# A change to a kernel

A Trainium2 kernel in raw Bass. Each change is traced through the code before it is run; then its result is given, and at the end why.

## The inputs

From the reference program:

~~~python
D_MODEL = 1024
BATCH = 1
SEQ = 1024
DEPTH = 2
DEC_BATCH = 8
DEC_SEQ = 1
PAST_LEN = 256
PAGE_SIZE = 128
N_A_LAYERS = DEPTH // 2
N_B_LAYERS = DEPTH - N_A_LAYERS
GROUP_SIZE = 16
N_GROUPS = D_MODEL // GROUP_SIZE
STATE_DIM = 64
N_HEADS = 8
HEAD_DIM = D_MODEL // N_HEADS // 2
ROT_DIM = HEAD_DIM // 4
ROPE_THETA = 500000.0
D_FF = ((8 * D_MODEL // 3 + 255) // 256) * 256
Q_BLOCK = 128
EPS = 1e-5
NEG = -1e30
kernel_name = "yoco_s5_diffattn_step"
~~~

The reference program's inputs, by name, type and shape:

~~~text
x_prompt: float32 [1, 1024, 1024]
x_sample: float32 [8, 1, 1024]
cache_k: float32 [20, 128, 8, 2, 64]
cache_v: float32 [20, 128, 8, 128]
state_ssm_re: float32 [1, 8, 64, 64]
state_ssm_im: float32 [1, 8, 64, 64]
page_table: int32 [8, 2]
mix_norm: float32 [2, 1024]
ffn_norm: float32 [2, 1024]
kv_norm: float32 [1024]
final_norm: float32 [1024]
ssm_a_re: float32 [1, 64, 64]
ssm_a_im: float32 [1, 64, 64]
ssm_log_dt: float32 [1, 64]
ssm_b_re: float32 [1, 64, 64, 16]
ssm_b_im: float32 [1, 64, 64, 16]
ssm_c_re: float32 [1, 64, 16, 64]
ssm_c_im: float32 [1, 64, 16, 64]
ssm_d: float32 [1, 1024]
glu_w_a: float32 [1, 1024, 1024]
glu_w_b: float32 [1, 1024, 1024]
w_q: float32 [1, 1024, 1024]
w_k: float32 [1024, 1024]
w_v: float32 [1024, 1024]
lambda_q1: float32 [1, 64]
lambda_k1: float32 [1, 64]
lambda_q2: float32 [1, 64]
lambda_k2: float32 [1, 64]
subln: float32 [1, 128]
w_o: float32 [1, 1024, 1024]
ffn_w_gate: float32 [2, 1024, 2816]
ffn_w_up: float32 [2, 1024, 2816]
ffn_w_down: float32 [2, 2816, 1024]
~~~

## The kernel

This version passes the check below. Parts that the changes do not touch are left out, as marked.

~~~python
import math
from contextlib import ExitStack
import numpy as np
import concourse.bass as bass
from concourse import mybir
F32 = mybir.dt.float32
F32R = mybir.dt.float32r
BF16 = mybir.dt.bfloat16
I32 = mybir.dt.int32
ALU = mybir.AluOpType
ACT = mybir.ActivationFunctionType
AXX = mybir.AxisListType.X
ds = bass.ds
P = 128
DM = 1024
KT = DM // P
SEQ = 1024
NS = 8
T = SEQ + NS
NC = 3
CW = T // NC
TB = CW // 4
# ... lines 23 to 32 left out
NG = 64
ST = 64
L = 8
NB = SEQ // L
PAIRS = NG // 2
PARTS = 4
PP = PAIRS // PARTS
GP = NG // PARTS
KQ = KT // PARTS
NW = 9
NJ, NI = 16, 8
NN = NW + NJ + NI
BW = NS + NB
HW_ = NS + 1 + NB
UW = 2 * NS + NB
# ... lines 48 to 65 left out
def build(nc, d):
    ctx = ExitStack()
    with ctx:
        top = [((nc.sbuf_base + 31) // 32) * 32]
        def place(name, shape, dt, at=None):
            size = int(np.prod(shape[1:])) * (2 if dt == BF16 else 4)
            size = (size + 31) // 32 * 32
            if at is None:
                at = top[0]
                top[0] += size
                return nc.alloc_sbuf_tensor_at(name, shape, dt, offset=at)
            off = at[0]
            at[0] += size
            assert at[0] <= at[1], (name, at)
            return nc.alloc_sbuf_tensor_at(name, shape, dt, offset=off)
        def sem(name):
            return ctx.enter_context(nc.semaphore(name))
        X_AT = top[0]
        X = place("X", [P, KT, T], F32)
        RAW_AT = top[0]
# ... lines 86 to 97 left out
        std = place("std", [P, NC, 4], F32)
        rstd = place("rstd", [P, NC, 4], F32)
# ... lines 100 to 117 left out
        act_hi = place("act_hi", [P, KT, T], F32R)
        act_lo = place("act_lo", [P, KT, T], F32R)
        HID_AT = top[0]
        hid_hi = place("hid_hi", [P, 2, 2, T], F32R)
        hid_lo = place("hid_lo", [P, 2, 2, T], F32R)
# ... lines 123 to 125 left out
        sq = place("sq", [P, 3, CW], F32, misc)
        acc = place("acc", [P, NC, CW], F32, misc)
        tmp = place("tmp", [P, 4, CW], F32, misc)
        R = place("R", [P, T], F32, misc)
        gate = place("gate", [P, NC, CW], F32, misc)
        Z = nc.alloc_sbuf_tensor_at("Z", [P, KT, T], F32, offset=HID_AT)
        Y = nc.alloc_sbuf_tensor_at("Y", [P, KT, T], F32, offset=ACT_AT)
        rx = [X_AT, X_AT + KT * T * 4]
        sinT = place("sinT", [P, PAIRS, NN], F32, rx)
        cosT = place("cosT", [P, PAIRS, NW], F32, rx)
        W_p = [place(f"W_{n}", [P, PP, L, 16], F32, rx) for n in ("rr", "ii", "ri", "ir")]
        b_in = place("b_in", [P, 2, PAIRS, 16], F32, rx)
        c_in = place("c_in", [P, 2, PAIRS, 16], F32, rx)
        negid = place("negid", [P, P], F32, rx)
# ... lines 140 to 149 stand in the diff
        d32 = place("d32", [32, 2, PAIRS], F32, ra)
        delta = place("delta", [32, 16], F32, ra)
        gb = place("gb", [P, PAIRS, 16], F32, ra)
        stdb = place("stdb", [P, UW], F32, ra)
        Rb = place("Rb", [P, UW], F32, ra)
        decay = place("decay", [P, PAIRS, NW], F32, ra)
        A_re = place("A_re", [P, PAIRS, NW], F32, ra)
# ... lines 157 to 185 stand in the diff
        re_ = [HID_AT, MISC_AT]
        stage = place("stage", [P, 4, T], F32, re_)
        roped = place("roped", [P, 2, T], F32, re_)
        rtmp = gate[:].rearrange("p n t -> p (n t)")
        cosr = place("cosr", [P, T], F32, re_)
        sinr = place("sinr", [P, T], F32, re_)
        rf = [ACT_AT, HID_AT]
        kh = place("kh", [P, 2, SEQ], F32, rf)
        qz = place("qz", [P, 2, 2, SEQ], F32, rf)
        vT = nc.alloc_sbuf_tensor_at("vT", [P, 2, SEQ], F32, offset=RAW_AT)
        vtok = place("vtok", [P, 2, KT, P], F32, rf)
        prob = place("prob", [P, 2, 2, SEQ], F32, rf)
        wmix = place("wmix", [P, 2, SEQ], F32, rf)
        wT = place("wT", [P, 2, SEQ], F32, rf)
        junk = place("junk", [P, P], F32, rf)
        O = nc.alloc_sbuf_tensor_at("O", [P, NH, KT, P], F32, offset=HID_AT)
# ... lines 202 to 209 left out
        oS = nc.alloc_sbuf_tensor_at("oS", [P, NS, NH], F32, offset=HID_AT + NH * KT * P * 4)
        assert HID_AT + (NH * KT * P + NS * NH) * 4 <= MISC_AT
# ... lines 212 to 214 left out
        wpad = nc.alloc_sbuf_tensor_at("wpad", [P, NPG, NS, NH, NS], F32, offset=RAW_AT + 8192)
        vpg = nc.alloc_sbuf_tensor_at("vpg", [P, 4, DM], F32, offset=MISC_AT)
        pair = [ctx.enter_context(nc.psum_tensor(f"pair{i}", [P, 1024], F32)) for i in range(4)]
        bank = [pair[i // 2][:, (i % 2) * 512:(i % 2) * 512 + 512] for i in range(8)]
        const0_in, const_in, b_loaded = sem("const0_in"), sem("const_in"), sem("b_loaded")
        x_in = [sem(f"x_in{n}") for n in range(NC)]
        w_in = [sem(f"w_in{r}") for r in range(4)]
        w_split, w_used = sem("w_split"), sem("w_used")
        w_hi_done = sem("w_hi_done")
# ... lines 224 to 228 left out
        xb_in = [sem(f"xb_in{j}") for j in range(XCH)]
        nb_sq, nb_ss, nb_std = sem("nb_sq"), sem("nb_ss"), sem("nb_std")
        s5_act = sem("s5_act")
        s5_pad = sem("s5_pad")
        s5_small = sem("s5_small")
        s5_zero = sem("s5_zero")
        s5_w, s5_g = sem("s5_w"), sem("s5_g")
        s5_sum, s5_sin, s5_sq, s5_cb, s5_sb = (sem(x) for x in ("s5_sum", "s5_sin", "s5_sq", "s5_cb", "s5_sb"))
        s5_bb, s5_bp = sem("s5_bb"), sem("s5_bp")
        s5_t, s5_rt, s5_k, s5_kc = (sem(x) for x in ("s5_t", "s5_rt", "s5_k", "s5_kc"))
# ... lines 239 to 245 stand in the diff
        gu_ready, gu_silu, hid_tmp, hid_hi_s, hid_lo_s = (
            sem(x) for x in ("gu_ready", "gu_silu", "hid_tmp", "hid_hi_s", "hid_lo_s"))
        dn_ready, dn_added = sem("dn_ready"), sem("dn_added")
        kv_ready, kv_evicted, kv_roped = sem("kv_ready"), sem("kv_evicted"), sem("kv_roped")
        kv_out = [sem(f"kv_out{i}") for i in range(4)]
        rope_in, rope_out = sem("rope_in"), sem("rope_out")
        lam_done = sem("lam_done")
        hd_in = [sem(f"hd_in{i}") for i in range(2)]
        a_vt, a_v, a_s, a_max, a_exp, a_mix = (sem(x) for x in ("a_vt", "a_v", "a_s", "a_max", "a_exp", "a_mix"))
        a_r, a_tr, a_wt, a_o, a_oa, a_oc = (sem(x) for x in ("a_r", "a_tr", "a_wt", "a_o", "a_oa", "a_oc"))
# ... lines 256 to 275 left out
        def cs(n):
            return slice(n * CW, (n + 1) * CW)
# ... lines 278 to 301 left out
        def _(sp):
# ... lines 303 to 309 left out
            for j in range(XCH):
                g0 = (j % 2) * (GP // 2)
                sp.dma_start(ublk[j // 2][:, g0:g0 + GP // 2, :], d["x_b"][:, j * (GP // 2):(j + 1) * (GP // 2), :]
                             ).then_inc(xb_in[j], 16)
                if j == 0:
# ... lines 315 to 319 left out
                    const(h0[:], d["s_h0"])
            const(ones[:], d["c_ones"])
            const(gains[:], d["gains"])
            const(identb[:], d["c_identb"])
            const(maskb[:], d["c_maskb"])
            for j in range(4):
                const(lamv[:, j, :], d["lam"][j:j + 1, :].to_broadcast([P, HD]))
            const(gsub[:], d["subln"])
            const(sel[:], d["c_sel"])
            const(pairsel[:], d["c_pairsel"])
            const(evenodd[:], d["c_evenodd"])
# ... lines 331 to 345 stand in the diff
                for n in range(L):
                    for g2 in range(2):
                        sp.dma_start(TM[16 * n:16 * n + 16, :, g2, (L - 1 - n) * 16:P],
                                     Kc[16 * g2:16 * g2 + 16, :, 0:(n + 1) * 16]).then_inc(t_in, 16)
                if q == PARTS - 1:
                    sp.wait_ge(t_in, 256 * PARTS)
                    sp.wait_ge(s5_sb, PARTS)
# ... lines 353 to 372 stand in the diff
                        sp.wait_ge(w_split, b * 4 + (first + r - 3))
                        sp.dma_start(w_raw[:, r, :],
                                     d["w"][ds(b * 4 + (first + r), 1)].rearrange("o p n -> (o p) n")
                                     ).then_inc(w_in[r], 16)
            load_units(4, SEG1)
            for x in range(4):
                sp.wait_ge(kv_out[x], n_out[x])
            sp.wait_ge(rope_out, 64)
            sp.wait_ge(kv_evicted, 6 * 3 * KT // 2)
# ... lines 382 to 384 left out
            def load_head(h, par):
                for c in range(2):
                    rows = slice(64 * c, 64 * c + 64)
                    for dst, src in ((kh[rows, par, :], k_v), (qz[rows, par, c, :], q_v)):
                        sp.dma_start(dst,
                                     src[ds(h, 1), c, :, :, 0:SEQ].rearrange("o m j t -> (o m) j t")
                                     ).then_inc(hd_in[par], 16)
                sp.dma_start(vT[:, par, :], d["vt"][ds(h, 1), :, 0:SEQ].rearrange("o e t -> (o e) t")
# ... lines 393 to 433 left out
            for n in range(NC):
                sp.wait_ge(y_done, 8 * n + 8)
                sp.dma_start(d["y_t"].rearrange("(k p) t -> p k t", p=P)[:, :, cs(n)], Y[:, :, cs(n)]
                             ).then_inc(y_out, 16)
            sp.wait_ge(y_out, 16 * NC)
            sp.wait_ge(ssm_out, 32)
        @block.gpsimd
        def _(pool):
            g = nc.gpsimd
            def split(u, r, q, first):
                pool.wait_ge(w_in[r], q * 16 + 16)
                if not first:
                    pool.wait_ge(w_used, u - 2)
                    settle(pool)
                g.tensor_copy(w_hi[:, r, :], w_raw[:, r, :]).then_inc(w_hi_done, 1)
                pool.wait_ge(w_hi_done, u + 1)
                settle(pool)
                g.tensor_tensor(w_lo[:, r, :], w_raw[:, r, :], w_hi[:, r, :].bitcast(F32), ALU.subtract
                                ).then_inc(w_split, 1)
            def split_units(first, last):
                with pool.Fori(first // 4, last // 4) as b:
                    for r in range(4):
                        split(b * 4 + r, r, b, False)
# ... lines 457 to 464 stand in the diff
            split_units(4, SEG1)
            pool.wait_ge(kv_ready, 9 * KT // 2)
            pool.wait_ge(w_split, SEG1)
            g.memset(qz[64:P, :, 0, :], 0.0).then_inc(q_zero, 1)
            pool.wait_ge(q_zero, 1)
            g.memset(qz[0:64, :, 1, :], 0.0).then_inc(q_zero, 1)
            pool.wait_ge(q_zero, 2)
            with pool.Fori(0, NS // 2) as bb:
                for par in range(2):
# ... lines 474 to 486 left out
        def _(act):
            a = nc.scalar
            def square(v, i, k, n):
                if v or i >= 3:
                    act.wait_ge(nm_add, i + (24 * v - 2))
                a.activation(sq[:, n if v == 1 else i % 3, :], X[:, k, cs(n)], ACT.Square).then_inc(nm_sq, 1)
# ... lines 493 to 496 left out
            def row(v, n):
                act.wait_ge(nm_bc, 3 * v + n + 1)
                a.activation(R[:, cs(n)], bank[6][:, 0:CW], ACT.Copy).then_inc(nm_r, 1)
            def high(w, first, last):
                for i in range(first, last):
                    n, k = i // KT, i % KT
                    act.wait_ge(at_tmp, 24 * w + i + 1)
                    a.activation(act_hi[:, k, cs(n)], tmp[:, i % 4, :], ACT.Copy).then_inc(at_hi, 1)
# ... lines 505 to 523 left out
            a.activation(sinT[:, :, 0:NW], sinT[:, :, 0:NW], ACT.Sin, scale=SIN_SCALE)
            a.activation(cosT[:], cosT[:], ACT.Sin, scale=SIN_SCALE).then_inc(s5_act, 1)
            for j in range(XCH):
                g0 = (j % 2) * (GP // 2)
# ... lines 528 to 532 left out
                a.activation(sqb[:, j % 2], ublk[j // 2][:, g0:g0 + GP // 2, :], ACT.Square).then_inc(nb_sq, 1)
            act.wait_ge(nb_ss, XCH)
            a.activation(stdb[:], bank[6][:, 0:UW], ACT.Sqrt, scale=1.0 / DM, bias=eps_t[:]).then_inc(nb_std, 1)
            def tables(q):
                CB, SB = CBs[q % 2], SBs[q % 2]
                flat = [x[:].rearrange("p a i j -> p (a i j)") for x in (CB, SB, CBt)]
                act.wait_ge(s5_sum, q + 1)
# ... lines 540 to 549 left out
            def padded(q):
# ... lines 551 to 555 left out
                for g2 in range(2):
                    rows = slice(64 * g2, 64 * g2 + 64)
                    last = a.activation(bpad[rows, q % 2, :, :, g2, :], bbar[rows, q % 2, 0:2], ACT.Copy)
                last.then_inc(s5_bp, 1)
            def turned(q):
                if q:
                    act.wait_ge(s5_vs, q)
                for r in range(4):
                    act.wait_ge(s5_t, 4 * q + r + 1)
                    a.activation(RT[:, 2 * r:2 * r + 2, :, :].rearrange("p a c n -> p (a c n)"),
                                 bank[4 + r], ACT.Copy).then_inc(s5_rt, 1)
            def samples(q):
                act.wait_ge(s5_vs, q + 1)
                if q >= 2:
                    act.wait_ge(s5_h, 2 * (q - 1))
                a.activation(vsb[:, q % 2].rearrange("p a x b -> p (a x b)"), bank[7][:, 0:2 * PP * NS], ACT.Copy
                             ).then_inc(s5_vsc, 1)
            def kernel_out(q):
                if q:
                    act.wait_ge(t_in, 256 * q)
                for r in range(2):
# ... lines 577 to 586 stand in the diff
                                 ACT.Gelu_apprx_tanh).then_inc(s5_gelu, 1)
            padded(0)
            tables(0)
            turned(0)
# ... lines 591 to 612 stand in the diff
                act.wait_ge(gl_done, m * 3 + (GL0 + n + 1))
                act.wait_ge(nm_add, m * 3 + (24 + n - 2))
                settle(act)
                a.activation(sq[:, n, :], X[:, ds(m, 1), cs(n)].rearrange("p o t -> p (o t)"), ACT.Square
                             ).then_inc(nm_sq, 1)
            with act.Fori(0, KT - 1) as m:
                for n in range(NC):
                    glu(m, n)
            def ffn_gate(f, tile, base):
                t = tile % 2
                par = (tile // 2) % 2
                for n in range(NC):
                    i = base + (3 * tile + n)
                    act.wait_ge(gu_ready, i + 1)
                    a.activation(gate[:, n, :], bank[2 * n][:, 0:CW], ACT.Silu).then_inc(gu_silu, 1)
                    act.wait_ge(hid_tmp, i + 1)
                    a.activation(hid_hi[:, par, t, cs(n)], tmp[:, n, :], ACT.Copy).then_inc(hid_hi_s, 1)
# ... lines 630 to 660 left out
            for tt in range(3 * KT):
                if tt % 2 == 0:
# ... lines 663 to 667 left out
                    for n in range(NC):
                        act.wait_ge(kv_ready, 3 * p + n + 1)
                        for x in range(2):
                            a.activation(stage[:, slots[tt + x][0], cs(n)], bank[2 * n + x][:, 0:CW], ACT.Copy,
# ... lines 672 to 674 left out
                slot, rot = slots[tt]
                which, m = (d["kt"], d["vt"], d["qt"])[tt // KT], tt % KT
                if not rot:
                    act.wait_ge(kv_evicted, 6 * (tt // 2) + 6)
                    act.dma_start(which[m], stage[:, slot, :]).then_inc(kv_out[slot], 16)
                    seen[slot] += 16
# ... lines 681 to 685 left out
            a.activation(qrow[:].rearrange("b c m j -> b m c j"),
                         pair[3][0:NS, :].rearrange("b (m c j) -> b m c j", m=8, c=HC), ACT.Copy
# ... lines 688 to 690 left out
            def v_rows(h, par):
                act.wait_ge(a_vt, h + 1)
                a.activation(vtok[:, par].rearrange("p b e -> p (b e)"), pair[2][:], ACT.Copy).then_inc(a_v, 1)
            def evict(v, c):
# ... lines 695 to 698 left out
                a.activation(wT[:, c % 2, 0:n], pair[2][:, 0:n], ACT.Copy).then_inc(a_wt, 1)
# ... lines 700 to 720 left out
            def rms(first, last):
                act.wait_ge(a_oa, last + 1)
                a.activation(orst[:, first:last], oss[:, first:last], ACT.Sqrt, scale=1.0 / P, bias=eps_t[:]
# ... lines 724 to 735 left out
            def head_high(h):
                act.wait_ge(on_tr, h + 1)
                a.activation(act_hi[:, h, 0:SEQ], pair[h % 2][:], ACT.Copy, scale=gsub[:]).then_inc(on_hi, 1)
            head_high(0)
            act.wait_ge(d_w, 1)
            a.activation(wtok[:].rearrange("p a b -> p (a b)"), bank[5][:, 0:192], ACT.Copy).then_inc(d_wc, 1)
# ... lines 742 to 746 left out
            a.activation(orow, pair[2][0:NS, :], ACT.Copy).then_inc(d_row, 1)
# ... lines 748 to 751 left out
            a.activation(act_hi[:, :, SEQ:T].rearrange("p h b -> p b h"), oS[:], ACT.Copy).then_inc(d_hi, 1)
# ... lines 753 to 756 left out
            for p in range(KT // 2 - 1):
                for n in range(NC):
# ... lines 759 to 763 left out
        def _(dve):
# ... lines 765 to 767 left out
            def add_square(v, i, n, wait=None):
                dve.wait_ge(nm_sq, i + (24 * v + 1))
                if wait is not None:
                    dve.wait_ge(nm_add, wait)
                slot = n if v == 1 else i % 3
                tt(acc[:, n, :], acc[:, n, :], sq[:, slot, :], ALU.add).then_inc(nm_add, 1)
# ... lines 774 to 786 left out
            def scaled(out, k, n, g, sl=None, view=lambda x: x):
                cols = cs(n) if sl is None else sl
                return v_.scalar_tensor_tensor(out, view(X[:, k, cols]), gains[:, g, k:k + 1], view(R[:, cols]),
                                               ALU.mult, ALU.mult)
            def normalise(v, w, g, first, last):
                def low(i):
                    dve.wait_ge(at_hi, 24 * w + i + 1)
                    n, k = i // KT, i % KT
                    tt(act_lo[:, k, cs(n)], tmp[:, i % 4, :], act_hi[:, k, cs(n)].bitcast(F32), ALU.subtract
                       ).then_inc(at_lo, 1)
                for i in range(first, last):
# ... lines 798 to 818 left out
            def norm_after_down(f, v, normal):
# ... lines 820 to 823 left out
                for q in range(24):
                    dve.wait_ge(dn_ready, base + (q + 1))
                    x = X[:, q % 8, cs(q // 8)]
                    tt(x, x, bank[q % 6][:, 0:CW], ALU.add).then_inc(dn_added, 1)
# ... lines 828 to 856 left out
            S9, SN = [P, PAIRS, NW], [P, PAIRS, NN]
            tt(decay[:], bc(lam, 2, S9), bc(nvec[:, 0:NW], 1, S9), ALU.mult).then_inc(s5_small, 1)
# ... lines 859 to 874 left out
            c.step(v_.tensor_scalar(pl[:, :, 0:NW], ph[:, :, 0:NW], 0.25, None, ALU.add))
            c.step(v_.tensor_scalar(cw, pl[:, :, 0:NW], MAGIC, MAGIC, ALU.add, ALU.subtract))
            tt(cw, pl[:, :, 0:NW], cw, ALU.subtract).then_inc(s5_small, 1)
            dve.wait_ge(s5_act, 3)
            c.add(tt(A_re[:], decay[:], cosT[:], ALU.mult))
            c.add(tt(A_im[:], decay[:], sinT[:, :, 0:NW], ALU.mult))
            c.add(v_.scalar_tensor_tensor(A_ni[:], sinT[:, :, 0:NW], -1.0, decay[:], ALU.mult, ALU.mult))
# ... lines 882 to 896 left out
            W4, B3 = [P, PP, L, 16], [P, PP, 16]
            S4, G4 = [P, PP, NI, NJ], [P, PP, NW, 16]
            def angles(q):
                pr = slice(q * PP, q * PP + PP)
                if q >= 2:
                    dve.wait_ge(s5_h, 2 * (q - 1))
                tt(CBs[q % 2][:], bc(sinT[:, pr, NW + NJ:NN], 3, S4), bc(sinT[:, pr, NW:NW + NJ], 2, S4), ALU.add
                   ).then_inc(s5_sum, 1)
# ... lines 905 to 908 left out
            def powers(q):
                pr = slice(q * PP, q * PP + PP)
                G_re, G_im = G_r[q % 2], G_i[q % 2]
                if q >= 2:
                    dve.wait_ge(s5_y, 8 * (q - 1))
                c_r, c_i = (bc(c_in[:, x, pr, :], 2, G4) for x in range(2))
                ar, ai = (bc(x[:, pr, :], 3, G4) for x in (A_re, A_im))
                c.add(tt(G_re[:], c_r, ar, ALU.mult))
                c.step(tt(G_t[:], c_i, ai, ALU.mult))
                tt(G_re[:], G_re[:], G_t[:], ALU.subtract).then_inc(s5_g, 1)
                c.add(tt(G_im[:], c_r, bc(A_ni[:, pr, :], 3, G4), ALU.mult))
                dve.wait_ge(s5_g, 2 * q + 1)
                c.step(tt(G_t[:], c_i, ar, ALU.mult))
                tt(G_im[:], G_im[:], G_t[:], ALU.subtract).then_inc(s5_g, 1)
                dve.wait_ge(s5_g, 2 * q + 2)
            def weights(q):
                pr, bb = slice(q * PP, q * PP + PP), bbar[:, q % 2]
# ... lines 926 to 936 left out
                if q:
                    dve.wait_ge(s5_t, 4 * q)
                ar, ai = bc(A_re[:, pr, 0:L], 3, W4), bc(A_im[:, pr, 0:L], 3, W4)
# ... lines 940 to 943 left out
            def states(q):
                pr, Hq = slice(q * PP, q * PP + PP), H[q % 2]
                CB, SB = CBs[q % 2], SBs[q % 2]
                dve.wait_ge(s5_vsc, q + 1)
                for x in range(2):
                    tt(hs[:, x, pr, :], hs[:, x, pr, :], vsb[:, q % 2, :, x, :], ALU.add)
                if q >= 2:
                    dve.wait_ge(s5_y, 8 * (q - 1))
                for x in range(2):
                    v_.tensor_copy(Hq[:, x, :, 0:NS], h0[:, x, pr, :])
                    v_.memset(Hq[:, x, :, NS:NS + 1], 0.0)
                dve.wait_ge(s5_sb, q + 1)
                for m in range(2):
                    dve.wait_ge(s5_v, 2 * q + m + 1)
                    if q or m:
                        dve.wait_ge(s5_h, 2 * q + m)
                    am = slice(4 * m, 4 * m + 4)
# ... lines 961 to 970 left out
                    for pp in range(4 * m, 4 * m + 4):
                        for x in range(2):
                            row = Vp[:, x, pp, :]
                            c.add(v_.tensor_tensor_scan(row, decay[:, q * PP + pp, NW - 1:NW].to_broadcast([P, NB]),
# ... lines 975 to 977 left out
                    g0, g1 = Vp[:, 0, am, :], Vp[:, 1, am, :]
                    h_r, h_i = (Hq[:, x, am, NS + 1:HW_] for x in range(2))
                    c.add(tt(h_r, g0, cb, ALU.mult))
                    c.add(tt(tw[:, 0], g1, sb_, ALU.mult))
                    c.add(tt(h_i, g0, sb_, ALU.mult))
                    c.step(tt(tw[:, 1], g1, cb, ALU.mult))
                    c.add(tt(h_r, h_r, tw[:, 0], ALU.subtract))
                    tt(h_i, h_i, tw[:, 1], ALU.add).then_inc(s5_h, 1)
                dve.wait_ge(s5_h, 2 * q + 2)
                for x in range(2):
                    last = v_.tensor_copy(fin[:, x, pr, :], Hq[:, x, :, HW_ - 1:HW_])
                if q == PARTS - 1:
                    last.then_inc(s5_fin, 1)
            def inputs(q):
                tt(ublk[q][:], ublk[q][:], bc(Rb[:], 1, [P, GP, UW]), ALU.mult).then_inc(u_done, 1)
            dve.wait_ge(b_loaded, 48)
            c.add(tt(b_in[:], b_in[:], bc(gb[:], 1, [P, 2, PAIRS, 16]), ALU.mult))
# ... lines 995 to 1003 left out
            S8 = [P, PAIRS, NS]
            s8 = Vp[:].rearrange("p x a n -> p (x a n)")[:, 0:PAIRS * NS].rearrange("p (a n) -> p a n", n=NS)
            a1r, a1i = bc(A_re[:, :, 1], 2, S8), bc(A_im[:, :, 1], 2, S8)
            c.add(tt(hs[:, 0], a1r, h0[:, 0], ALU.mult))
            c.add(tt(s8, a1i, h0[:, 1], ALU.mult))
            c.step(tt(d32[:, 0], d32[:, 0], d32[:, 1], ALU.mult))
            c.step(tt(hs[:, 0], hs[:, 0], s8, ALU.subtract))
            c.add(tt(hs[:, 1], a1r, h0[:, 1], ALU.mult))
            c.add(tt(s8, a1i, h0[:, 0], ALU.mult))
            dve.wait_ge(s5_pad, 2)
            c.add(tt(dI[0:32], bc(delta[:], 1, [32, PAIRS, 16]), bc(d32[:, 0], 2, [32, PAIRS, 16]), ALU.mult))
            c.sync()
            tt(hs[:, 1], hs[:, 1], s8, ALU.add).then_inc(s5_small, 1)
# ... lines 1017 to 1019 left out
            for q in range(PARTS):
                states(q)
                if q + 1 < PARTS:
                    powers(q + 1)
                if q + 2 < PARTS:
                    weights(q + 2)
                    angles(q + 2)
                    inputs(q + 2)
                if q + 1 < PARTS:
                    sines(q + 1)
            lv = lamv[:].rearrange("p (a b) n -> p a b n", a=2)
            c.step(tt(lv[:, :, 0, :], lv[:, :, 0, :], lv[:, :, 1, :], ALU.mult))
            c.add(v_.tensor_scalar(gsub[:], gsub[:], 1.0 - LAM_INIT, None, ALU.mult))
# ... lines 1033 to 1038 stand in the diff
                tt(act_lo[:, k, SEQ:T], Z[:, k, SEQ:T], act_hi[:, k, SEQ:T].bitcast(F32), ALU.subtract
                   ).then_inc(z_lo, 1)
            def glu(m, n, last=False):
                dve.wait_ge(gl_sig, m * 3 + (n + 1))
                if last and n == 2:
                    dve.wait_ge(at_lo, KT)
                tt(tmp[:, n, :], bank[2 * n][:, 0:CW], gate[:, n, :], ALU.mult).then_inc(gl_mul, 1)
                dve.wait_ge(gl_mul, m * 3 + (n + 1))
                x = X[:, ds(m, 1), cs(n)].rearrange("p o t -> p (o t)")
                tt(x, x, tmp[:, n, :], ALU.add).then_inc(gl_done, 1)
# ... lines 1049 to 1051 left out
            for n in range(NC):
                dve.wait_ge(x_in[n], 16)
            with dve.Fori(0, KT - 1) as m:
                for n in range(NC):
                    glu(m, n)
            def hidden(tile, base):
                for n in range(NC):
# ... lines 1059 to 1062 left out
                    tt(tmp[:, n, :], gate[:, n, :], bank[2 * n + 1][:, 0:CW], ALU.mult).then_inc(hid_tmp, 1)
                    dve.wait_ge(hid_hi_s, i + 1)
                    h = (slice(None), (tile // 2) % 2, tile % 2, cs(n))
                    tt(hid_lo[h], tmp[:, n, :], hid_hi[h].bitcast(F32), ALU.subtract).then_inc(hid_lo_s, 1)
            def down(base):
                for q in range(24):
                    dve.wait_ge(dn_ready, base + (q + 1))
                    x = X[:, q % 8, cs(q // 8)]
                    tt(x, x, bank[(6 + q) % 8][:, 0:CW], ALU.add).then_inc(dn_added, 1)
            def ffn(f, v, normal):
                hidden(0, 66 * f)
                hidden(1, 66 * f)
                with dve.Fori(0, (NIT - 1) // 2) as b:
                    for half in range(2):
                        hidden(2 + 2 * half, b * 12 + 66 * f)
                        hidden(3 + 2 * half, b * 12 + 66 * f)
                        down(b * 48 + (24 * half + 264 * f))
                norm_after_down(f, v, normal)
            norm_after(1, 0, 2, lambda n: glu(KT - 1, n, True))
            ffn(0, 2, lambda first, last: normalise(2, 1, 4, first, last))
            for kvq_tile in range(3 * KT):
                if kvq_tile == 2 * KT - 2:
                    for n in range(NC):
# ... lines 1086 to 1089 left out
                slot = slots[kvq_tile][0]
                if slots[kvq_tile][1]:
                    if m == 0:
                        continue
                    x1, x2 = stage[:, slots[kvq_tile - 1][0], :], stage[:, slot, :]
# ... lines 1095 to 1102 left out
                    v_.tensor_copy(keep[:, 0:2, :], roped[:, :, SEQ:T]).then_inc(d_smp, 2)
                    v_.memset(dsc[:, 2:3], 0.0).then_inc(kv_roped, 1)
                else:
                    v_.tensor_copy(keep[:, m, :], stage[:, slot, SEQ:T]).then_inc(d_smp, 1)
# ... lines 1107 to 1170 left out
            def head_low(h):
                dve.wait_ge(on_hi, h + 1)
                v_.scalar_tensor_tensor(act_lo[:, h, 0:SEQ], pair[h % 2][:], gsub[:],
                                        act_hi[:, h, 0:SEQ].bitcast(F32), ALU.mult, ALU.subtract).then_inc(on_lo, 1)
# ... lines 1175 to 1198 left out
            tt(act_lo[:, :, SEQ:T].rearrange("p h b -> p b h"), oS[:],
               act_hi[:, :, SEQ:T].bitcast(F32).rearrange("p h b -> p b h"), ALU.subtract).then_inc(d_lo, 1)
            clear_sums(3)
            def out_pair(p, n):
                dve.wait_ge(op_ready, 3 * p + n + 1)
                for x in range(2):
                    o = X[:, 2 * p + x, cs(n)]
                    tt(o, o, bank[2 * n + x][:, 0:CW], ALU.add).then_inc(op_added, 1)
# ... lines 1207 to 1210 left out
            for p in range(KT // 2 - 1):
                for n in range(NC):
                    out_pair(p, n)
            norm_after(3, 3, 3, lambda n: out_pair(KT // 2 - 1, n))
            def final(first, last):
                for i in range(first, last):
                    n, k = i // KT, i % KT
                    dve.wait_ge(nm_r, 3 * 4 + n + 1)
                    scaled(Y[:, k, cs(n)], k, n, 5).then_inc(y_done, 1)
            ffn(1, 4, final)
        @block.tensor
        def _(pe):
# ... lines 1223 to 1231 left out
                              ones[:, 0:1], True, True)
                last.then_inc(nm_ss, 1)
            def spread(v, n):
                pe.wait_ge(nm_diag, 3 * v + n + 1)
                if v or n:
                    pe.wait_ge(nm_r, 3 * v + n)
                for j in range(4):
                    last = mm(bank[6][:, j * TB:(j + 1) * TB], ones[0:TB, :], diag[:, j, :], True, True)
                last.then_inc(nm_bc, 1)
            def norm_beside(v, items):
# ... lines 1242 to 1249 stand in the diff
                    if first and k == 0:
                        ins.then_inc(w_used, 1)
# ... lines 1252 to 1259 stand in the diff
                    beside[n, 0]()
                dense(bank[2 * n + 1][:, 0:CW], (u + 1) % 4, n, act_hi, act_lo).then_inc(ready, 1)
                if (n, 1) in beside:
                    beside[n, 1]()
            pe.wait_ge(const0_in, n_const[0])
            pe.wait_ge(const_in, n_const[1])
            for j in range(XCH):
                pe.wait_ge(nb_sq, j + 1)
                for g in range(GP // 2):
                    last = mm(bank[6][:, 0:UW], blk1[:], sqb[:, j % 2, g, :], j == 0 and g == 0,
                              j == XCH - 1 and g == GP // 2 - 1)
                last.then_inc(nb_ss, 1)
            def inputs(q):
# ... lines 1273 to 1278 left out
                if q >= 2:
                    pe.wait_ge(s5_gelu, 8 * (q - 1))
                for r in range(4):
# ... lines 1282 to 1286 left out
                    last.then_inc(s5_t, 1)
# ... lines 1288 to 1291 left out
                for m in range(2):
                    for pp in range(4):
                        for x in range(2):
                            for g2 in range(2):
                                pi = 4 * m + pp
                                last = mm(bank[2 * m + x][64 * g2:64 * g2 + 64, pp * NB:(pp + 1) * NB],
                                          RT[:, pi, x, 64 * g2:64 * g2 + 64], ublk[q][:, 2 * pi + g2, 2 * NS:UW],
                                          True, True)
                    last.then_inc(s5_v, 1)
                for pi in range(PP):
                    for x in range(2):
                        for g2 in range(2):
                            last = mm(bank[7][64 * g2:64 * g2 + 64, (2 * pi + x) * NS:(2 * pi + x + 1) * NS],
                                      RT[:, pi, x, 64 * g2:64 * g2 + 64], ublk[q][:, 2 * pi + g2, 0:NS], True, True)
                last.then_inc(s5_vs, 1)
            def kernels(q):
                G_re, G_im = G_r[q % 2], G_i[q % 2]
                pe.wait_ge(s5_g, 2 * q + 2)
# ... lines 1310 to 1312 left out
                for r in range(2):
                    if q:
                        pe.wait_ge(s5_gelu, 8 * (q - 1) + r + 5)
                    for x in range(4):
                        pi = 4 * r + x
                        out = bank[4 + r][0:32, x * P:(x + 1) * P]
                        mm(out, bpad[:, q % 2, 0, pi].rearrange("p g h -> p (g h)"),
                           G_re[:, pi, 0:L, :].rearrange("p n h -> p (n h)"), True, False)
                        mm(out[:, 0:16], ident[:, 0:32], dI[:, q * PP + pi, :], False, False)
                        last = mm(out, bpad[:, q % 2, 1, pi].rearrange("p g h -> p (g h)"),
                                  G_im[:, pi, 0:L, :].rearrange("p n h -> p (n h)"), False, True)
                    last.then_inc(s5_k, 1)
            def outputs_s5(q):
                G_re, G_im, Hq = G_r[q % 2], G_i[q % 2], H[q % 2]
                pe.wait_ge(t_in, 256 * q + 256)
                if q + 1 < PARTS:
                    pe.wait_ge(s5_vsc, q + 2)
                for it in range(4):
                    pe.wait_ge(s5_h, 2 * q + it // 2 + 1)
                    if it >= 2:
                        pe.wait_ge(s5_gelu, 8 * q + 2 * it - 2)
                    at = 4 + 2 * (it % 2)
                    for y in range(2):
                        pi = 2 * it + y
                        for Gx, x in ((G_re, 0), (G_im, 1)):
                            for g2 in range(2):
                                rows = slice(64 * g2, 64 * g2 + 64)
                                t_.matmul(bank[at + g2][:, y * BW:(y + 1) * BW],
                                          Gx[rows, pi, 1:NW, :].rearrange("p n h -> p (n h)"), Hq[rows, x, pi, 0:BW],
                                          start=y == 0 and x == 0, stop=False, skip_group_check=True)
                    for g2 in range(2):
                        for y in range(2):
                            pi = 2 * it + y
                            last = t_.matmul(bank[at + g2][:, y * BW:(y + 1) * BW], TM[:, pi, g2, :],
                                             ublk[q][:, 2 * pi + g2, NS:UW], start=False, stop=y == 1,
                                             skip_group_check=True)
                        last.then_inc(s5_y, 1)
            inputs(0)
            kernels(0)
            for q in range(PARTS):
                if q + 1 < PARTS:
                    inputs(q + 1)
# ... lines 1355 to 1366 stand in the diff
            glu(KT // 2 - 1, 0)
            last_chunks, first_chunks = norm_beside(1, (22, 23))
            glu(KT // 2 - 1, 1, last_chunks)
            def ffn(f, w, first_chunks, v):
                u0, hb, db = (U_FFN0, U_FFN1)[f], 66 * f, DN0 + 264 * f
                def gate_up(b, u, tile, spare, beside={}):
                    pe.wait_ge(w_split, b * 12 + (u + 2))
                    for n in range(NC):
                        if tile == 0:
# ... lines 1376 to 1378 left out
                        if spare is not None:
                            pe.wait_ge(dn_added, b * 48 + (db + spare(n)))
                        pair_of_units(n, u, gu_ready, beside)
                def down(b, u, i):
                    pe.wait_ge(w_split, b * 12 + (u + 2))
                    for q in range(24):
# ... lines 1385 to 1391 left out
                        down_tile(bank[(6 + q) % 8][:, 0:CW], u, i, q)
                def down_tile(out, u, i, q):
                    n, j = q // 8, q % 8
                    for t in range(2):
                        wh, wl = (x[:, (u + t) % 4, j * P:(j + 1) * P] for x in (w_hi, w_lo))
                        hh, hl = (x[:, i % 2, t, cs(n)] for x in (hid_hi, hid_lo))
# ... lines 1398 to 1405 left out
                def down_last(u, i):
                    pe.wait_ge(w_split, u + 2)
                    for q in range(24):
# ... lines 1409 to 1411 left out
                        down_tile(bank[q % 6][:, 0:CW], u, i, q)
# ... lines 1413 to 1422 left out
                for b in range((NIT - 1) // 2):
                    for half in range(2):
                        u = u0 + 4 + 6 * half
                        for t in range(2):
                            spare = (lambda n: 24 * half - 4 + 2 * n)
                            gate_up(b, u + 2 * t, 2 + 2 * half + t, spare if t == 0 else None)
                        down(b, u + 4, half)
                down_last(u0 + 4 + 60, NIT - 1)
            ffn(0, 0, first_chunks, 2)
            def projections(b, x, w=0, beside={}):
                pe.wait_ge(w_split, b * 4 + (U_KVQ + x + 2))
                for n in range(NC):
# ... lines 1435 to 1438 left out
                    pair_of_units(n, U_KVQ + x, kv_ready, beside)
# ... lines 1440 to 1553 left out
            for p in range(KT // 2):
                pe.wait_ge(w_split, U_O + 2 * p + 2)
                for n in range(NC):
                    pe.wait_ge(op_added, OP0 + 6 * (p - 1) + 2 * n + 2)
                    pair_of_units(n, U_O + 2 * p, op_ready, last_chunks if p == KT // 2 - 1 else {}, p > 0)
# ... lines 1559 to 1561 left out
def constants():
    f = np.float32
    nvec = np.concatenate([np.arange(NW), L * np.arange(NJ), L * NJ * np.arange(NI)]).astype(f)
    p = np.arange(P)
    inv = (f(500000.0) ** (-np.arange(0, ROT, 2, dtype=f) / f(ROT))).astype(f)
    pos = np.concatenate([np.arange(SEQ), np.full(NS, NPG * PAGE)]).astype(f)
# ... lines 1568 to 1604 left out
def kernel(x_prompt, x_sample, cache_k, cache_v, state_ssm_re, state_ssm_im, page_table,
# ... lines 1606 to 1613 left out
    def by_state(x):
        x = x.reshape((PAIRS, P) + x.shape[2:])
        return np.moveaxis(x, 1, 0)
    def by_pair(x):
        return x.reshape(PAIRS, 32).T
    def by_block(prompt, sample):
        rows = np.zeros((L, 16, NG, UW), np.float32)
        rows[0, :, :, 0:NS] = sample.reshape(NS, NG, 16).transpose(2, 1, 0)
        rows[L - 1, :, :, NS:2 * NS] = rows[0, :, :, 0:NS]
        rows[..., 2 * NS:] = prompt.reshape(NB, L, NG, 16)[:, ::-1].transpose(1, 3, 2, 0)
        return rows.reshape(P, NG, UW)
    are, aim, ldt = np_(ssm_a_re)[0], np_(ssm_a_im)[0], np_(ssm_log_dt)[0]
    arrays = {
        "x_t": np.concatenate([np_(x_prompt)[0].T, np_(x_sample)[:, 0].T], axis=1),
# ... lines 1628 to 1646 left out
    outs = {"kt": (KT, P, T), "vt": (KT, P, T), "y_t": (DM, T), "ssm_p": (P, 2, PAIRS, 1),
            "ssm_s": (P, 2, PAIRS, NS)}
    scratch = {"z": (DM, T), "qt": (KT, P, T), "qrow": (NS, DM)}
# ... lines 1650 to 1661 left out
    k = r["kt"].reshape(KT, NH, 2, 8, T).transpose(4, 1, 2, 0, 3).reshape(T, NH, 2, HD)
    v = r["vt"].transpose(2, 0, 1)
    y = r["y_t"].T
    def states(x, n):
        return x.reshape(P, PAIRS, n).transpose(2, 1, 0).reshape(1, n, NG, ST)
    sp_, ss = r["ssm_p"], r["ssm_s"]
    return (y[None, :SEQ], y[SEQ:, None], k[None, :SEQ], v[None, :SEQ], states(sp_[:, 0], 1), states(sp_[:, 1], 1),
            k[SEQ:, None], v[SEQ:, None], states(ss[:, 0], NS), states(ss[:, 1], NS))
~~~

## The check

Each version is built for the chip and then run in the instruction-level simulator with its race detector on. The run must end, and the outputs must be finite and agree with the reference within bounds. A version can fail by a data race, a semaphore race, a deadlock, NaN or inf, wrong values, a read of memory that it has not written, or a refusal by the build. The simulator fills memory that was never written with NaN and refuses most reads of bytes that still belong to an earlier tile.

## Change 1, to the kernel above

~~~diff
--- before.py
+++ after.py
@@ -140,10 +140,7 @@
         blk1 = place("blk1", [P, P], F32, rx)
         ra = [ACT_AT, HID_AT]
         a_in = place("a_in", [P, 3, PAIRS], F32, ra)
-        h0 = place("h0", [P, 2, PAIRS, NS], F32, ra)
-        hs = place("hs", [P, 2, PAIRS, NS], F32, ra)
         vsb = place("vsb", [P, 2, PP, 2, NS], F32, ra)
-        fin = place("fin", [P, 2, PAIRS, 1], F32, ra)
         one_t = place("one_t", [P, 1], F32, ra)
         nvec = place("nvec", [P, NN], F32, ra)
         sm = place("sm", [P, 16, PAIRS], F32, ra)
@@ -157,29 +154,36 @@
         A_im = place("A_im", [P, PAIRS, NW], F32, ra)
         A_ni = place("A_ni", [P, PAIRS, NW], F32, ra)
         bbar = place("bbar", [P, 2, 3, PP, 16], F32, ra)
-        H = [place(f"H{i}", [P, 2, PP, HW_], F32, ra) for i in range(2)]
-        ublk2 = place("ublk2", [P, GP, UW], F32, ra)
+        rw = [RAW_AT + 16384, RAW_AT + 3 * 16384]
+        H = [place(f"H{i}", [P, 2, PP, HW_], F32, x) for i, x in ((0, ra), (1, rw))]
+        ublk0 = place("ublk0", [P, GP, UW], F32, ra)
+        ublk1 = place("ublk1", [P, GP, UW], F32, ra)
         rb = [HID_AT, END]
         assert PP * 2 * P <= KQ * T
         RT = place("RT", [P, PP, 2, P], F32, rb)
+        rb[0] = HID_AT + KQ * T * 4
         sqb = nc.alloc_sbuf_tensor_at("sqb", [P, 2, GP // 2, UW], F32, offset=rb[0])
         Vp = place("Vp", [P, 2, PP, NB], F32, rb)
         tw = place("tw", [P, 2, 4, NB], F32, rb)
+        ublk2 = place("ublk2", [P, GP, UW], F32, rb)
+        zblk = place("zblk", [P, GP, BW], F32, rb)
         TM = place("TM", [P, PP, 2, P], F32, rb)
-        zblk = place("zblk", [P, GP, BW], F32, rb)
-        ublk3 = place("ublk3", [P, GP, UW], F32, rb)
         dI = place("dI", [P, PAIRS, 16], F32, rb)
         G_t = place("G_t", [P, PP, NW, 16], F32, rb)
-        rw = [RAW_AT + 16384, RAW_AT + 3 * 16384]
-        G_r = [place(f"G_re{i}", [P, PP, NW, 16], F32, x) for i, x in ((0, rw), (1, ra))]
-        G_i = [place(f"G_im{i}", [P, PP, NW, 16], F32, x) for i, x in ((0, rw), (1, ra))]
-        ublk = [place(f"ublk{i}", [P, GP, UW], F32, rw) for i in range(2)] + [ublk2, ublk3]
+        G_r = [place(f"G_re{i}", [P, PP, NW, 16], F32, x) for i, x in ((0, ra), (1, rw))]
+        G_i = [place(f"G_im{i}", [P, PP, NW, 16], F32, x) for i, x in ((0, ra), (1, rw))]
+        ublk = [ublk0, ublk1, ublk2, place("ublk3", [P, GP, UW], F32, rw)]
         bpad = place("bpad", [P, 2, 2, PP, 2, 16], F32, rw)
         rc = [RAW_AT, RAW_AT + 16384]
         Kc = place("Kc", [32, PP, P], F32, rc)
         CBt = place("CBt", [P, PP, NI, NJ], F32, rc)
         CBs = [place(f"CB{i}", [P, PP, NI, NJ], F32, x) for i, x in ((0, rc), (1, ra))]
         SBs = [place(f"SB{i}", [P, PP, NI, NJ], F32, x) for i, x in ((0, rc), (1, ra))]
+        rs = [HID_AT - 2 * 2048 - 256, HID_AT]
+        assert ra[0] <= rs[0]
+        h0 = place("h0", [P, 2, PAIRS, NS], F32, rs)
+        hs = place("hs", [P, 2, PAIRS, NS], F32, rs)
+        fin = place("fin", [P, 2, PAIRS, 1], F32, rs)
         rd = [HID_AT, MISC_AT]
         ph = place("ph", [P, PAIRS, NN], F32, rd)
         pl = place("pl", [P, PAIRS, NN], F32, rd)
@@ -239,7 +243,8 @@
         s5_v, s5_vs, s5_vsc, s5_h, s5_fin = (sem(x) for x in ("s5_v", "s5_vs", "s5_vsc", "s5_h", "s5_fin"))
         s5_y, s5_gelu = sem("s5_y"), sem("s5_gelu")
         s5_ti = sem("s5_ti")
-        z_in = [sem(f"z_in{i}") for i in range(3)]
+        z_in = [sem(f"z_in{i}") for i in range(4)]
+        z_last = [sem(f"z_last{i}") for i in range(2)]
         t_in, z_out, ssm_out = (sem(x) for x in ("t_in", "z_out", "ssm_out"))
         z_hi, z_lo = sem("z_hi"), sem("z_lo")
         gl_ready, gl_sig, gl_mul, gl_done = (sem(x) for x in ("gl_ready", "gl_sig", "gl_mul", "gl_done"))
@@ -331,15 +336,15 @@
             const(eye8[:], d["c_eye8"])
             const(ptab[:], d["page_table"])
             z_v = d["z"].rearrange("(q g h) t -> q h g t", q=PARTS, g=GP)
+            z_k = d["z"].rearrange("(k p) t -> p k t", p=P)
+            def store_z(q, g0, g1, done, stored):
+                sp.wait_ge(s5_gelu, done)
+                for s in range(L):
+                    sp.dma_start(z_v[q, :, g0:g1, s * NB:(s + 1) * NB], zblk[16 * s:16 * s + 16, g0:g1, NS:BW]
+                                 ).then_inc(stored, 16)
+                sp.dma_start(z_v[q, :, g0:g1, SEQ:T], zblk[0:16, g0:g1, 0:NS]).then_inc(stored, 16)
             sp.wait_ge(s5_zero, 1)
             for q in range(PARTS):
-                if q == PARTS - 1:
-                    sp.wait_ge(s5_t, 4 * PARTS)
-                    sp.wait_ge(s5_sum, PARTS)
-                    sp.wait_ge(s5_g, 2 * PARTS)
-                    for n in range(NC):
-                        sp.dma_start(X[:, :, cs(n)], d["x_t"].rearrange("(k p) t -> p k t", p=P)[:, :, cs(n)]
-                                     ).then_inc(x_in[n], 16)
                 sp.wait_ge(s5_kc, 2 * q + 2)
                 if q:
                     sp.wait_ge(s5_y, 8 * q)
@@ -353,20 +358,24 @@
                     sp.wait_ge(s5_h, 2 * (PARTS - 1))
                     for r in range(4):
                         sp.dma_start(w_raw[:, r, :], d["w"][r]).then_inc(w_in[r], 16)
+                    sp.wait_ge(z_out, 144 * (PARTS - 1))
+                    sp.wait_ge(s5_vs, PARTS)
+                    sp.dma_start(Z[:, 0:2], z_k[:, 0:2]).then_inc(z_in[0], 16)
                     sp.wait_ge(s5_fin, 1)
+                    sp.dma_start(Z[:, 2:6], z_k[:, 2:6]).then_inc(z_in[1], 16)
                     sp.dma_start(d["ssm_p"], fin[:]).then_inc(ssm_out, 16)
                     sp.dma_start(d["ssm_s"], hs[:]).then_inc(ssm_out, 16)
-                    sp.wait_ge(z_out, 144 * (PARTS - 1))
-                    sp.dma_start(Z[:, 0:4], d["z"].rearrange("(k p) t -> p k t", p=P)[:, 0:4]).then_inc(z_in[0], 16)
-                sp.wait_ge(s5_gelu, 8 * q + 8)
-                for s in range(L):
-                    sp.dma_start(z_v[q, :, :, s * NB:(s + 1) * NB], zblk[16 * s:16 * s + 16, :, NS:BW]
-                                 ).then_inc(z_out, 16)
-                sp.dma_start(z_v[q, :, :, SEQ:T], zblk[0:16, :, 0:NS]).then_inc(z_out, 16)
-            sp.wait_ge(z_out, PARTS * 9 * 16)
-            for x in (1, 2):
-                k = slice(2 * x + 2, 2 * x + 4)
-                sp.dma_start(Z[:, k], d["z"].rearrange("(k p) t -> p k t", p=P)[:, k]).then_inc(z_in[x], 16)
+                if q < PARTS - 1:
+                    store_z(q, 0, GP, 8 * q + 8, z_out)
+                else:
+                    store_z(q, 0, GP // 2, 8 * q + 4, z_last[0])
+                    store_z(q, GP // 2, GP, 8 * q + 8, z_last[1])
+            for x in range(2):
+                sp.wait_ge(z_last[x], 144)
+                sp.dma_start(Z[:, 6 + x:7 + x], z_k[:, 6 + x:7 + x]).then_inc(z_in[2 + x], 16)
+            for n in range(NC):
+                sp.dma_start(X[:, :, cs(n)], d["x_t"].rearrange("(k p) t -> p k t", p=P)[:, :, cs(n)]
+                             ).then_inc(x_in[n], 16)
             def load_units(first, last):
                 with sp.Fori(0, (last - first) // 4) as b:
                     for r in range(4):
@@ -457,8 +466,8 @@
             g.memset(bpad[:], 0.0).then_inc(s5_pad, 1)
             g.memset(dI[:], 0.0).then_inc(s5_pad, 1)
             g.memset(TM[:], 0.0).then_inc(s5_zero, 1)
-            pool.wait_ge(s5_h, 2 * PARTS)
-            pool.wait_ge(s5_y, 8 * (PARTS - 1))
+            pool.wait_ge(s5_fin, 1)
+            pool.wait_ge(s5_y, 8 * PARTS)
             pool.wait_ge(s5_k, 2 * PARTS)
             for r in range(4):
                 split(r, r, 0, True)
@@ -577,10 +586,10 @@
                     act.wait_ge(s5_k, 2 * q + r + 1)
                     a.activation(Kc[:, 4 * r:4 * r + 4, :].rearrange("p a n -> p (a n)"), bank[4 + r][0:32, :], ACT.Copy
                                  ).then_inc(s5_kc, 1)
-            def gelu(q):
-                if q:
+            def gelu(q, first, last):
+                if q and not first:
                     act.wait_ge(z_out, 144 * q)
-                for r in range(8):
+                for r in range(first, last):
                     act.wait_ge(s5_y, 8 * q + r + 1)
                     a.activation(zblk[:].rearrange("p (a y) n -> p a y n", y=2)[:, 2 * (r // 2):2 * (r // 2) + 2, r % 2, :],
                                  bank[4 + r % 4][:, 0:2 * BW].rearrange("p (a n) -> p a n", a=2),
@@ -591,22 +600,28 @@
             samples(0)
             kernel_out(0)
             tables(1)
+            def z_high(k):
+                act.wait_ge(z_in[0 if k < 2 else 1 if k < 6 else k - 4], 16)
+                a.activation(act_hi[:, k, 0:SEQ].rearrange("p (b s) -> p b s", s=L),
+                             Z[:, k, 0:SEQ].rearrange("p (s b) -> p b s", s=L), ACT.Copy)
+                a.activation(act_hi[:, k, SEQ:T], Z[:, k, SEQ:T], ACT.Copy).then_inc(z_hi, 1)
             for q in range(PARTS):
                 if q + 1 < PARTS:
                     padded(q + 1)
                     turned(q + 1)
                     samples(q + 1)
-                gelu(q)
+                gelu(q, 0, 4)
+                if q == PARTS - 1:
+                    act.wait_ge(s5_fin, 1)
+                    z_high(0)
+                    z_high(1)
+                gelu(q, 4, 8)
                 if q + 1 < PARTS:
                     kernel_out(q + 1)
                 if q + 2 < PARTS:
                     tables(q + 2)
-            act.wait_ge(ssm_out, 32)
-            for k in range(KT):
-                act.wait_ge(z_in[max(k // 2 - 1, 0)], 16)
-                a.activation(act_hi[:, k, 0:SEQ].rearrange("p (b s) -> p b s", s=L),
-                             Z[:, k, 0:SEQ].rearrange("p (s b) -> p b s", s=L), ACT.Copy)
-                a.activation(act_hi[:, k, SEQ:T], Z[:, k, SEQ:T], ACT.Copy).then_inc(z_hi, 1)
+            for k in range(2, KT):
+                z_high(k)
             def glu(m, n):
                 act.wait_ge(gl_ready, m * 3 + (n + 1))
                 a.activation(gate[:, n, :], bank[2 * n + 1][:, 0:CW], ACT.Sigmoid).then_inc(gl_sig, 1)
@@ -1033,6 +1048,8 @@
             v_.reduce_sum(lamt[:, 0:2], lv[:, :, 0, :], axis=AXX).then_inc(lam_done, 1)
             for k in range(KT):
                 dve.wait_ge(z_hi, k + 1)
+                if k == KT - 2:
+                    dve.wait_ge(ssm_out, 32)
                 tt(act_lo[:, k, 0:SEQ].rearrange("p (b s) -> p b s", s=L),
                    Z[:, k, 0:SEQ].rearrange("p (s b) -> p b s", s=L),
                    act_hi[:, k, 0:SEQ].bitcast(F32).rearrange("p (b s) -> p b s", s=L), ALU.subtract)
@@ -1242,8 +1259,10 @@
                 return ({(1, 0): lambda: sums(v, 0, items[0]), (1, 1): lambda: spread(v, 0),
                          (2, 0): lambda: sums(v, 1, items[1]), (2, 1): lambda: spread(v, 1)},
                         {(0, 0): lambda: sums(v, 2, 24), (0, 1): lambda: spread(v, 2)})
-            def dense(out, slot, n, rhs_hi, rhs_lo, first=False):
+            def dense(out, slot, n, rhs_hi, rhs_lo, first=False, arrive=None):
                 for k in range(KT):
+                    if arrive is not None:
+                        pe.wait_ge(arrive, k + 1)
                     wh, wl = (w[:, slot, k * P:(k + 1) * P] for w in (w_hi, w_lo))
                     ah, al = rhs_hi[:, k, cs(n)], rhs_lo[:, k, cs(n)]
                     ins = mm(out, wh, ah, k == 0, False)
@@ -1252,8 +1271,8 @@
                     mm(out, wh, al, False, False)
                     last = mm(out, wl, ah, False, k == KT - 1)
                 return last
-            def pair_of_units(n, u, ready, beside={}, release=True):
-                last = dense(bank[2 * n][:, 0:CW], u % 4, n, act_hi, act_lo, n == 0 and release)
+            def pair_of_units(n, u, ready, beside={}, release=True, arrive=None):
+                last = dense(bank[2 * n][:, 0:CW], u % 4, n, act_hi, act_lo, n == 0 and release, arrive)
                 if n == NC - 1:
                     last.then_inc(w_used, 1)
                 if (n, 0) in beside:
@@ -1355,12 +1374,11 @@
                 outputs_s5(q)
                 if q + 1 < PARTS:
                     kernels(q + 1)
-            pe.wait_ge(z_lo, KT)
             def glu(i, half, beside={}):
                 pe.wait_ge(w_split, i * 4 + (2 * half + 2))
                 for n in range(NC):
                     pe.wait_ge(gl_done, i * 6 + (GL0 + 3 * half - 3 + n + 1))
-                    pair_of_units(n, 2 * half, gl_ready, beside)
+                    pair_of_units(n, 2 * half, gl_ready, beside, arrive=z_lo if (i, half, n) == (0, 0, 0) else None)
             for i in range(KT // 2 - 1):
                 for half in range(2):
                     glu(i, half)
~~~

### Trace

1. The diff in order.
- Placement: `h0`, `hs`, `fin` move to `rs` at the end of `act_lo`. `ublk0`, `ublk1`, `G_re0`, `G_im0` go to `ra`; `H1`, `G_re1`, `G_im1`, `ublk3` go to `rw`. `ublk2`, `zblk`, `TM` are re-laid in `rb`.
- Semaphores: four `z_in`, two new `z_last`.
- SP: `store_z`; earlier loads of Z[:,0:2] and Z[:,2:6]; two halves of the last store; X loaded last.
- Pool: waits `s5_fin` 1 and `s5_y` 32.
- ACT: `gelu(q, first, last)`, with `z_high(0)` and `z_high(1)` between the halves at q=3.
- DVE: `ssm_out` wait at k=6.
- PE: `arrive` waits inside the first dense.

2. `ra` in bytes from ACT_AT. `a_in` 384, `vsb` to 1408, `one_t` 1440, `nvec` 1600, `sm` 3648, `d32` 3904, `delta` 3968, `gb` 6016, `stdb` 6592, `Rb` 7168, `decay` 8320, three A tables to 11776, `bbar` 14848, `H0` 23616, `ublk0` 32832, `ublk1` 42048, `G_re0` 46656, `G_im0` 51264, `CB1` 55360, `SB1` 59456. `rs` starts at 66048 - 4352 = 61696, so the assert holds by 2240 bytes. `h0` 2048, `hs` 2048 and `fin` 256 fill `rs` exactly.

3. `rw` holds 8768 + 4608 + 4608 + 9216 + 4096 = 31296 of 32768 bytes. `rb` from HID_AT: `RT` 0..8192, then 8256; `Vp` to 16448, `tw` 20544, `ublk2` 29760, `zblk` 38464, `TM` 46656, `dI` 48704, `G_t` 53312. That is 64 bytes above the former end. The misc set `sq`, `acc`, `tmp`, `R`, `gate` sums to 22016 bytes; starting at HID_AT + 33024 it would reach 55040. END itself is left out, but nothing printed points to an overflow.

4. Do early writers collide? `sqb` covers 8256..17472, under `Vp` and `tw` only, so `ublk2` at 20544, loaded at the start, stays clear. `ph` and `pl` end at 8448. They overlap `sqb` by 192 bytes, inside the 256 they shared when it began at 8192, so the ordering between those same instructions covers it. `TM`, `dI` and `bpad` memsets touch no early tile. No collision.

5. Is the load of Z[:,0:2], bytes 0..8256, safe? It covers `RT`. PE's last read of it is in `inputs(3)`, ending in `s5_vs`; `sp.wait_ge(s5_vs, PARTS)` precedes. DRAM rows 0..255 are q=0, and `z_out` 432 is the full count for q=0..2. Ordered.

6. Z[:,2:6] covers 8256..24768: `Vp`, `tw` and the head of `ublk2`. `s5_fin` ends DVE's use of `Vp` and `tw`. `ublk2` is last read in `outputs_s5(2)`, and at q=3 SP has passed `sp.wait_ge(s5_y, 8 * q)` = 24. Rows 256..767 are q=1 and q=2, already stored.

7. Last half stores. `gelu` r=0..3 writes groups 0..7: r=0 gives 0 and 2, r=1 gives 1 and 3, r=2 gives 4 and 6, r=3 gives 5 and 7. `store_z(3, 0, 8, 28, z_last[0])` reads exactly these, and channel 768 + 16g + h makes them block k=6. The other half is k=7. Each `z_last` gets nine DMAs, 144, and the wait is for the full 144; the Trainium skill's DMA page says only the full increment shows that the data landed.

8. Could the Z6 load destroy `zblk` while half two is stored? Z6 is 24768..28896, inside `ublk2`, which ends at 29760. Z7 is 28896..33024 and reaches `zblk`, but it follows the `z_last[1]` wait as well as `z_last[0]`. Closed by those two waits.

9. `z_high(0)` and `z_high(1)` write ACT_AT 0..8256 while PE may still run `outputs_s5(3)`. PE then reads `G_re1`, `G_im1`, `H1`, `ublk3` in `rw` and `TM` in `rb`. The bytes hit are `vsb` and `decay`, last read in `states(3)`, closed by `act.wait_ge(s5_fin, 1)`. Indices: k=0,1 use `z_in[0]`, k=2..5 use `z_in[1]`, 6 uses `z_in[2]`, 7 uses `z_in[3]`.

10. DVE's `act_lo` for k=0 and 1 covers 33024..41280, inside `ublk1`. Its last PE reader is q=1, and `z_hi` comes after ACT's `s5_y` 28 wait. For k=2 and up, ACT has waited for `s5_y` 32. `CB1` and `SB1` are used at q=3, but `states(3)` precedes on DVE, which has then waited for `s5_h` 8 and for `z_hi`, raised behind ACT's `s5_fin` wait. k=6 spans 57792..61920 and enters `h0`; k=7 spans `hs` and `fin`. `ssm_out` 32 is awaited before k=6, and `act_hi` ends at 33024, so ACT needs no such wait.

11. PE's first dense. `w_split` 2 precedes it, then `z_lo` 1..8 for k=0..7, all produced by DVE. Bank 0 was last read by DVE in `states(3)`, and the first `z_lo` increment follows it. ACT's `gelu` reads banks 4..7 while PE is in bank 0, so there is no shared bank. The dense into bank 1 starts after `z_lo` 8, as do those into banks 4 and 5 for n=2.

12. Pool overwrites `rw` with weights. `H1` is read by PE (`s5_y` 32) and by the `fin` copy (`s5_fin`), `ublk3` and G tables of index 1 by PE, `bpad` by kernels (`s5_k` 8). All three are awaited. The strengthened waits match the moves.

13. X load lost its `s5_t`, `s5_sum` and `s5_g` waits. Now it sits after `z_last[1]`, hence after `s5_gelu` 32 and `s5_y` 32. PE's `kernels(3)` needed `s5_g` 8, `s5_vs` 4 implies the `W_p` reads ended, and SP's `s5_sb` 4 follows ACT's `s5_sum` 4. The chains replace the direct waits. DVE still waits on `x_in[n]` before using X.

14. Cycle check at q=3: SP waits on `z_out` 432, `s5_vs` and `s5_fin` before storing. `states(3)` needs `inputs(3)` and `samples(3)`, both before `gelu(3)` on ACT. ACT's wait on `z_in[0]` needs no later `s5_gelu`. `outputs_s5(3)` needs `t_in` 1024, issued earlier. `s5_gelu` 28 is reached before `z_high(0)`, and 32 needs PE and the waits on `s5_fin` and `z_in[0]` ahead of it on ACT. No cycle.

15. Forecast: the riskiest new access is ACT writing `act_hi[:, 0:2]` during the last output products. It is closed by `act.wait_ge(s5_fin, 1)` together with the move of the q=3 operands out of `ra`. The Z7 load over `zblk` is closed by the `z_last` waits. Residual risk lies in left-out lines. A pass is expected.

Verdict before the run: it passes the check (chance of passing: 88 in 100).

### Result

The version passed the check.

## Why change 1 passed

A near version failed with a data race:

~~~text
RaceCondition: Single-core race (core 0)
WRITE(w_hi_51) without proper synchronization with prior op READ(H1_118) which is DVE instruction #318, but this WRITE is only synchronized with DVE instructions through #317.
Prior Instruction I-3477 : DVE TensorCopy wait:S[s5_h]>=8 out=[dt.float32@fin_144_set+24:[[64, 128], [1, 8]]] in=[dt.float32@H1_118_set+136:[[2192, 128], [137, 8]]] 
Current Instruction I-928 :  PL TensorCopy wait:S[w_in0]>=16 out=[dt.float32r@w_hi_51_set:[[4096, 128], [1, 1024]]] in=[dt.float32@w_raw_50_set:[[4096, 128], [1, 1024]]]  update:S[w_hi_done]++1
~~~

From that version to this one (the hunks that bear on the fault; 4 others are left out):

~~~diff
--- before.py
+++ after.py
@@ -466,5 +467,5 @@
             g.memset(dI[:], 0.0).then_inc(s5_pad, 1)
             g.memset(TM[:], 0.0).then_inc(s5_zero, 1)
-            pool.wait_ge(s5_h, 2 * PARTS)
+            pool.wait_ge(s5_fin, 1)
             pool.wait_ge(s5_y, 8 * PARTS)
             pool.wait_ge(s5_k, 2 * PARTS)
~~~

The place most easily broken is the memory that Pool's `split` overwrites. The change moves `H1` into `rw`, where the message shows `w_hi` overlapping it. `H1` has two kinds of last reader: PE in `outputs_s5(3)`, and DVE's `v_.tensor_copy(fin[:, x, pr, :], Hq[:, x, :, HW_ - 1:HW_])`, issued after `dve.wait_ge(s5_h, 2 * q + 2)`.

The near version had `pool.wait_ge(s5_h, 2 * PARTS)`. That count, 8, is reached before the `fin` copies run, so it orders Pool behind DVE only through the instruction that raised it. The message says so: the `w_hi` write is synchronised with DVE through #317, while the read of `H1` is #318, itself waiting on `s5_h` >= 8. The passing version has `pool.wait_ge(s5_fin, 1)`; `s5_fin` is raised by the last `fin` copy at q=3, so both copies lie behind it. `pool.wait_ge(s5_y, 8 * PARTS)` covers PE. The deciding rule comes from the message: a wait orders only what its increment follows.

The diff of change 1 separates `z_last[0]` and `z_last[1]`, and gives Z[:,6] and Z[:,7] their own `z_in`. With shared counts, 144 * 4 could be filled partly by the second half's stores; the skill's DMA page warns of two DMAs in flight sharing a semaphore. No message shown reports this fault in the near version.

On a chip. No chip run of this version is shown, and a pass in the simulator leaves that open.

The trace in hindsight. The forecast was right. Step 12 decided it: it named the `fin` copy as a reader of `H1` and `s5_fin` as its guard, exactly the pair in the message. Steps 7 and 8 closed the stores and the Z7 load over `zblk` by full, separate counts. Recounts agree: `ra` ends at 59456 below `rs` at 61696, `rw` holds 31296 of 32768, `zblk` spans 29760 to 38464. Step 9 is incomplete where it says that the bytes hit are `vsb` and `decay`: bytes 0..8256 also hold `a_in`, `one_t`, `nvec`, `sm`, `d32`, `delta`, `gb`, `stdb` and `Rb`. The printed DVE reads of those tiles come before `states(3)`, so `s5_fin` covers them too. The result settles the space doubt of step 3, where END and the misc start rested on left-out lines. Step 13's order for X rests partly on left-out waits in `weights`, `sines` and `inputs`. Step 15 named the `act_hi` write as riskiest; the near run failed at the Pool write instead.

To carry over. When a buffer moves under memory that another engine later overwrites, list every last reader, including small copies issued after the semaphore that counts the main work, and check that for each compute engine among them the overwriting engine waits, directly or through a chain, on the increment of its last reader or of a later compute instruction or explicit drain of the same engine, or that a draining barrier of both engines stands between.
